# A change to a kernel

A Trainium2 kernel in raw Bass. Each change is traced through the code before it is run; then its result is given, and at the end why.

## The inputs

From the reference program:

~~~python
D_MODEL = 2048
BATCH = 1
SEQ = 256
DEPTH = 2
EPS = 1e-6
LRU_HEADS = 12
LRU_HEAD_DIM = 128
LRU_WIDTH = LRU_HEADS * LRU_HEAD_DIM
CONV_WIDTH = 4
LRU_C = 8.0
DIL_PATTERNS = ((128, 1), (512, 4), (2048, 16))
N_DIL = 3
ATT_HEADS_PER_GROUP = 4
ATT_HEAD_DIM = 128
ATT_HEADS = N_DIL * ATT_HEADS_PER_GROUP
ATT_WIDTH = ATT_HEADS * ATT_HEAD_DIM
ATT_OUT = ATT_HEADS_PER_GROUP * ATT_HEAD_DIM
EVEN_SIZES = (LRU_WIDTH, LRU_WIDTH, ATT_WIDTH, ATT_WIDTH, ATT_WIDTH, ATT_OUT)
EVEN_IN = 2 * LRU_WIDTH + 3 * ATT_WIDTH + ATT_OUT
EVEN_OUT = LRU_WIDTH + ATT_OUT
GLA_HEADS = 4
GLA_DK = 128
GLA_DV = 256
GLA_KW = GLA_HEADS * GLA_DK
GLA_VW = GLA_HEADS * GLA_DV
GLA_RANK = 16
GLA_TAU = 16.0
GLA_CHUNK = 64
SG_GROUPS = 4
SG_GROUP_DIM = 256
SG_WIDTH = SG_GROUPS * SG_GROUP_DIM
SG_CHUNK = 128
ODD_SIZES = (GLA_KW, GLA_KW, GLA_VW, GLA_RANK, GLA_VW, SG_WIDTH, SG_WIDTH, SG_WIDTH)
ODD_IN = 2 * GLA_KW + 2 * GLA_VW + GLA_RANK + 3 * SG_WIDTH
ODD_OUT = GLA_VW + SG_WIDTH
def setup_inputs(seed=0):
    out = dict(first_inputs(seed))
    for name, value in second_inputs(seed + 1).items():
        if name != "x":
            out[name + "_2"] = value
    return out
def setup_inputs(seed=0):
    import zlib
    import numpy as np
    out = dict(_drawn_inputs(seed))
    spreads = {}
    factors = {'hgrn_norm_g_2': 8.0, 'gdn_norm_g_2': 8.0, 'nsa_cmp_pos_2': 6.089}
    for name, (base, spread) in spreads.items():
        noise = np.random.default_rng([zlib.crc32(name.encode()), seed]).standard_normal(out[name].shape)
        drawn = base * np.exp(spread * noise) if base else spread * noise
        out[name] = __import__('jax').numpy.asarray(drawn.astype(out[name].dtype))
    for name, factor in factors.items():
        out[name] = (out[name] * factor).astype(out[name].dtype)
    return out
~~~

## The kernel

This version passes the check below. Parts that the changes do not touch are left out, as marked.

~~~python
from contextlib import ExitStack
import numpy as np
import concourse.bass as bass
from concourse import mybir
F32 = mybir.dt.float32
F32R = mybir.dt.float32r
I32 = mybir.dt.int32
ALU = mybir.AluOpType
ACT = mybir.ActivationFunctionType
AX = mybir.AxisListType
MUL, ADD, SUB, MAX, MIN = ALU.mult, ALU.add, ALU.subtract, ALU.max, ALU.min
D = 2048
# ... lines 13 to 22 left out
C_ID = 0
C_ZERO = 128
C_TRI = 256
# ... lines 26 to 49 left out
def constants():
# ... lines 51 to 53 left out
    for level in range(7):
        h = 1 << level
        parts.append((s // (2 * h) == t // (2 * h)) & (s // h != t // h))
    parts.append(np.full((128, 1), EPS))
    parts.append(np.full((128, 8), -0.5))
    return np.concatenate([np.asarray(x, np.float32) for x in parts], axis=1)
def distances():
    out = []
    big = 1e32
    for dil, most in ((1, 128), (4, 512), (16, 2048), (1, 512)):
        for base, n in ((0, 128), (128, 256)):
            d = base + np.arange(128)[:, None] - np.arange(n)[None, :]
            ok = (d >= 0) & (d <= most) & (d % dil == 0)
            out.append(np.where(ok, d, big))
    for keep in (False, True):
        for base in (0, 128):
            d = base + np.arange(128)[:, None] - (16 * np.arange(15)[None, :] + 31)
            v = (d >= 0) if keep else np.where(d >= 0, d, big)
            out += [v, np.zeros((128, 1))]
    return np.concatenate([np.asarray(x, np.float32) for x in out], axis=1)
def bc(ap, shape):
    return ap.to_broadcast(shape)
def inst(ap, i):
    return ap[:, i * 128:(i + 1) * 128]
def halves(ap):
    return ap.rearrange("p (c n) -> p c n", c=2)
def by_tile(ap):
    return ap.rearrange("p (h a t) -> p a h t", h=4, a=2)
def heads(ap):
    return ap.rearrange("p (h t) -> p h t", t=128)
def later(ap, h):
    return ap.rearrange("p (m n) -> p m n", n=2 * h)[:, :, h:2 * h]
def first(ap, h):
    return ap.rearrange("p (m n) -> p m n", n=2 * h)[:, :, 0:h]
def mixed(a, b, h):
    n = a.shape[1]
    return bass.AP(a.tensor, a.offset, [list(a.ap[0]), [2 * h, n // (2 * h)], [b.offset - a.offset + h, 2], [1, h]])
def packed(ap, h):
    return ap.rearrange("p (m n) -> p m n", n=h)
def skew(n, m):
    for t in range(n + m - 1):
        yield [(s, t - s) for s in reversed(range(m)) if 0 <= t - s < n]
class Bank:
    def __init__(self, i, n, t):
        self.i, self.n, self.t = i, n, t
SHARED = {
# ... lines 100 to 106 stand in the diff
    "gate_dve": ("gate_mu", "gate_u", "gate_v", "gate_w", "gate_y"),
    "gdn_dve": ("gd_bcast", "gd_kb", "gd_l2", "gd_prod", "gd_t0", "gd_tn", "gd_tri", "gd_tt", "gd_unit", "gd_v1", "gd_vb"),
    "gdn_pe": ("gd_lm", "gd_lu", "gd_lT", "gd_new", "gd_newm", "gd_o", "gd_prods", "gd_spread", "gd_ss", "gd_tT", "gd_u0", "gd_u1", "gd_vT"),
}
COUNTED_ON = {name: sem for sem, names in SHARED.items() for name in names}
class Values:
    def __init__(self, nc, ctx):
        self.nc, self.ctx = nc, ctx
        self.sems = {}
        self.value = {}
        self.banks = {}
        self.counted = False
        self.again()
    def again(self):
        self.n = {}
    def sem(self, name):
        if name not in self.sems:
            self.sems[name] = self.ctx.enter_context(self.nc.semaphore(name))
        return self.sems[name]
    def add(self, name, by, key):
        sem = COUNTED_ON.get(name, name)
        self.n[sem] = self.n.get(sem, 0) + by
        self.value[(name, *key)] = (sem, self.n[sem])
        return sem, self.n[sem]
class Blank:
    def op(self, *args, **kw):
        return self
    activation = tensor_tensor = tensor_scalar = scalar_tensor_tensor = tensor_copy = reciprocal = op
    tensor_reduce = copy_predicated = tensor_tensor_scan = memset = preload_act_table_set = op
    matmul = transpose = dma_start = wait_ge = then_inc = op
def whole(n):
    return -(-n // 128) * 128
class Memory:
    def __init__(self, nc, ctx, a):
        self.nc, self.ctx, self.a = nc, ctx, a
        sb = self.sb
        self.raw = [sb(f"raw{i}", [128, TILE])[:, :] for i in range(NRAW)]
        self.hi = [sb(f"whi{i}", [128, HALF], F32R)[:, :] for i in range(NSPLIT)]
        self.lo = [sb(f"wlo{i}", [128, HALF], F32R)[:, :] for i in range(NSPLIT)]
        self.x = sb("xres", [128, 2, D])
        self.xx = sb("xx", [128, 2, 16, 256], F32R)
        self.xhi, self.xlo = self.xx[:, 0, :, :], self.xx[:, 1, :, :]
        self.cst = sb("cst", [128, whole(C_N)])
# ... lines 150 to 154 left out
        self.ident = self.cst[:, C_ID:C_ID + 128]
# ... lines 156 to 174 left out
    def lev(self, level):
        return self.cst[:, C_LEV + level * 128:C_LEV + (level + 1) * 128]
# ... lines 177 to 215 left out
    def layer3(self, own):
# ... lines 217 to 232 left out
        self.l3_dt = take(1536)
# ... lines 234 to 293 left out
    def wait_ge(self, *event):
        if event not in self.k.value:
            assert not self.k.counted, event
            return
        name, n = self.k.value[event]
        if self.seen.get(name, 0) < n:
            self.seen[name] = n
            self.e.wait_ge(self.k.sem(name), n)
    def up(self, name, *key, frees=()):
        self.last = self.k.add(name, 1, key)
        for b in frees:
            self.k.value["free", b.i, b.n] = self.last
        return self.k.sem(self.last[0]), 1
# ... lines 307 to 317 left out
    def bank(self, *key):
        return self.k.banks[key]
# ... lines 320 to 371 left out
class Sync(Lane):
# ... lines 373 to 382 left out
    def program(self):
# ... lines 384 to 401 left out
        for i, (tt, n0, n1) in enumerate(((0, 0, 2), (0, 2, 4), (1, 0, 2), (1, 2, 3), (1, 3, 4))):
            ns = slice(n0 * 512, n1 * 512)
# ... lines 404 to 406 left out
class Pool(Lane):
# ... lines 408 to 441 left out
    def post_root(self, norm, src, nbs, gpost, loaded):
        self.rsqrt(1, norm, 0)
        for nb in nbs:
            if nb == 3:
                self.rsqrt(1, norm, 1)
            ns = slice(nb * 512, (nb + 1) * 512)
# ... lines 448 to 451 left out
    def inverse_masks(self, H):
        m = self.m
        for level in range(1, 7):
            if level == 1:
                self.wait_ge("gd_l2", H)
            else:
                self.wait_ge("gd_lm", H, level - 1)
            self.e.tensor_tensor(heads(m.l3_dt[:, 0:512]), heads(m.l3_mx[:, 512:1024]),
                                 bc(m.lev(level).unsqueeze(1), [128, 4, 128]), MUL).then_inc(*self.up("gd_mask", H, level))
# ... lines 461 to 505 left out
class Scalar(Lane):
    def split(self, i):
# ... lines 508 to 517 left out
        self.e.activation(m.hi[i % NSPLIT][:, 0:w], m.raw[t % NRAW][:, off:off + w], ACT.Copy).then_inc(*self.up("hi", i))
# ... lines 519 to 528 left out
    def x_hi(self, norm, i, gain):
# ... lines 530 to 532 left out
        for j in range(2):
            c = 2 * i + j
            self.e.activation(m.xhi[:, c, :], b.t[:, j * 256:(j + 1) * 256], ACT.Copy, scale=gain(c)).then_inc(
# ... lines 536 to 590 left out
    def x_hi2(self, norm, i, tt, name):
# ... lines 592 to 594 left out
        for j in range(2):
            c = 2 * i + j
            self.e.activation(m.xhi[:, c, tt * 128:(tt + 1) * 128], b.t[:, j * 128:(j + 1) * 128], ACT.Copy,
# ... lines 598 to 619 left out
    def turn(self, tag, c0, nch, read):
        m, e = self.m, self.e
        for c in range(0, nch, 2):
# ... lines 623 to 625 left out
            e.activation(m.xhi[:, c0 + c:c0 + c + 2, :], halves(b.t), ACT.Copy).then_inc(*self.up("turn_hi", tag, c))
            yield
    def to_lhs(self, tag, src, c, n, *events):
# ... lines 629 to 631 left out
        self.e.activation(m.xhi[:, c:c + n, :], src, ACT.Copy).then_inc(*self.up("lhs_hi", tag, c))
    def evict(self, out, tag, nb, q, scale=None, func=ACT.Copy):
# ... lines 634 to 638 left out
    def out_part(self, tag, part, ks, dst=None, last=False, first=True, norm=None, held=False):
        m, e = self.m, self.e
        for nb in range(2 if held else 4):
            self.proj(len(ks))
            ns = slice(nb * 512, (nb + 1) * 512)
            for tt in range(2):
                xs = (m.x if dst is None else dst)[:, tt, ns]
                if dst is not None and first:
                    self.wait_ge("acc", tag, part, nb)
                    b = self.bank("acc", tag, part, nb, tt)
                    e.activation(xs, b.t, ACT.Copy).then_inc(*self.up("evicted", tag, nb, tt, frees=[b]))
# ... lines 650 to 662 left out
    def decayed(self, tag, g):
        m, e = self.m, self.e
        for now in skew(9, 3):
            for s, it in now:
                h = 1 << max(it - 1, 0)
                if s == 0 and 0 < it < 8:
# ... lines 669 to 671 left out
                    e.activation(m.l3_y[it % 2].rearrange("p (m c n) -> p m c n", c=2, n=h),
                                 mixed(m.l3_s[:, 0:512], m.l3_t[:, 512:1024], h), ACT.Copy).then_inc(
                        *self.up("da_y", tag, it))
                if s == 2 and it in (6, 7):
# ... lines 676 to 679 left out
                    for j in range(128 // h):
                        ps, ts = slice(j * h, j * h + h), slice((j ^ 1) * h, (j ^ 1) * h + h)
                        e.activation(dst[ps, :, ts], src[ps, :, ts], ACT.Copy).then_inc(
                            *self.up("da_block", tag, it, j, frees=[b] if j + 1 == 128 // h else ()))
                if s == 2 and it == 8:
                    self.wait_ge("da_mm", tag, 8)
                    b = self.bank("da_mm", tag, 8)
                    e.activation(m.l3_hc, b.t, ACT.Copy).then_inc(*self.up("da_cross", tag, frees=[b]))
            yield
        for tt in range(2):
# ... lines 690 to 692 left out
            e.activation(m.l3_ho[:, tt, :], b.t, ACT.Copy).then_inc(*self.up("da_out", tag, tt, frees=[b]))
# ... lines 694 to 752 left out
        R, I, TH = m.l1_r, m.l1_i, m.l1_xa
# ... lines 754 to 796 left out
    def attention1(self):
        m, e = self.m, self.e
        for t in range(8 * 2 + 5):
# ... lines 800 to 804 left out
            if t >= 5 and t % 2 == 1 and (t - 5) // 2 < 8:
# ... lines 806 to 813 left out
                e.activation(pt[:, 0:w], b.t[:, 0:w], ACT.Copy).then_inc(*self.up("l1_moved", it, 0, frees=[b]))
                if n > 4:
                    b = self.bank("l1_pT", it, 1)
                    e.activation(pt[:, 512:n * 128], b.t[:, 0:(n - 4) * 128], ACT.Copy).then_inc(
# ... lines 818 to 860 left out
    def gla_attention(self):
# ... lines 862 to 874 left out
        e.activation(Ac[:, :], b.t, ACT.Copy).then_inc(*self.up("da_cross", "gla", frees=[b]))
        yield
        for tt in range(2):
            for g in range(0, 4, 2):
# ... lines 879 to 881 left out
                e.activation(o[:, tt, g * 256:(g + 2) * 256], b.t, ACT.Copy).then_inc(
# ... lines 883 to 940 left out
        for H in range(2):
# ... lines 942 to 985 left out
    def block_tokens(self, dst, tag, nb, z=None):
# ... lines 987 to 990 left out
        for tt in range(2):
            if z is not None:
                self.wait_ge("conv", 1, z, 3, 3)
            self.evict(dst[:, tt, :], tag, nb, tt, self.m.cell(2, "scale_x2")[:, tt:tt + 1],
                       ACT.Silu if tag == "l3_g" else ACT.Copy)
    def conv(self, H, parts=(0, 1, 2)):
        m, e = self.m, self.e
        for part in parts:
            dst = m.l3_qk[:, 4 * part:4 * part + 4, :] if part < 2 else m.l3_vt
            for c0 in (0, 2):
                for ch in (c0, c0 + 1):
# ... lines 1002 to 1006 left out
                    e.activation(dst[:, ch, :], m.l3_z[:, part * 4 + ch, 0:256], ACT.Copy,
                                 scale=m.c("gdn_conv", part * 8 + H * 4 + ch)).then_inc(*self.up("conv0", H, part, ch))
# ... lines 1009 to 1014 left out
    def silu_part(self, H, part):
# ... lines 1016 to 1018 left out
        self.e.activation(p, p, ACT.Silu).then_inc(*self.up("gd_silu", H, part))
    def gdn(self, H):
        m, e = self.m, self.e
        qk, sm, DT, Tm, Tt, U = m.l3_qk, m.l3_sm, m.l3_dt, m.l3_tm, m.l3_tt, m.l3_mx
# ... lines 1023 to 1027 left out
        if H == 0:
# ... lines 1029 to 1031 left out
            e.activation(bsv, b.t[:, 0:128].rearrange("p (a n) -> p a n", a=2)[:, :, 0:16], ACT.Copy).then_inc(
# ... lines 1033 to 1047 left out
        if H == 0:
            yield
            self.wait_ge("small_sum")
            b = self.bank("small_sum")
            e.activation(sm[:, :, 24:32], b.t[:, 0:16].rearrange("p (a n) -> p a n", a=2), ACT.Copy).then_inc(
                *self.up("small", 5, frees=[b]))
            yield
        for now in skew(4, 3):
            for s, g in now:
                dst = DT[:, (g % 3) * 512:(g % 3) * 512 + 512]
                if s == 0:
                    x2 = qk[:, 2 * g:2 * g + 2, :].rearrange("p c n -> p (c n)")
                    self.wait_ge("gd_silu", H, g // 2)
                    if g >= 3:
                        self.wait_ge("gd_unit", H, g - 3)
                    e.activation(dst, x2, ACT.Square).then_inc(*self.up("gd_sq", H, g))
                if s == 2:
                    self.wait_ge("gd_ss", H, g)
                    b = self.bank("gd_ss", H, g)
                    e.activation(dst, b.t, ACT.Ln, bias=m.cst[:, C_EPS:C_EPS + 1]).then_inc(
                        *self.up("gd_ln", H, g, frees=[b]))
                    self.wait_ge("gd_ln", H, g)
                    e.activation(dst, dst, ACT.Exp, scale=-0.5).then_inc(*self.up("gd_root", H, g))
            yield
        for now in skew(4, 3):
            yield
        self.wait_ge("gd_kb", H, 3)
        e.activation(DT, DT, ACT.Exp).then_inc(*self.up("gd_decay", H))
        yield
        for now in skew(8, 2):
            yield
        yield
        for g in range(2):
            self.wait_ge("gd_tT", H, g)
            b = self.bank("gd_tT", H, g)
            e.activation(Tm[:, g * 512:(g + 1) * 512], b.t, ACT.Copy).then_inc(*self.up("gd_tm", H, 0, g, frees=[b]))
        for level in range(1, 7):
            yield
            w = 1 << level
            if level == 1:
                self.wait_ge("gd_tm", H, 0, 1)
            else:
                self.wait_ge("gd_tt", H, level - 1)
            e.activation(DT[:, 512:1024].rearrange("p (m c n) -> p m c n", c=2, n=w), mixed(Tm[:, 512:1024], Tt[:, 0:512], w),
                         ACT.Copy).then_inc(*self.up("gd_mix", H, level))
            self.wait_ge("gd_lm", H, level)
# ... lines 1094 to 1099 stand in the diff
        e.activation(U[:, 0:512], b.t, ACT.Copy).then_inc(*self.up("gd_u", H, 0, frees=[b]))
        yield
        yield
        self.wait_ge("gd_u1", H)
        b = self.bank("gd_u1", H)
        e.activation(U[:, 512:1024], b.t, ACT.Copy).then_inc(*self.up("gd_u", H, 1, frees=[b]))
        self.f.add("mid")
        yield
        for tt in range(2):
            self.wait_ge("gd_o", H, tt)
            b = self.bank("gd_o", H, tt)
            e.activation(m.l3_vb[:, tt, :], b.t, ACT.Copy).then_inc(*self.up("gd_out", H, tt, frees=[b]))
        yield from self.headnorm(f"gd{H}", m.l3_vb, 4, 128, DT, ("gd_out", H, 1))
        self.ends(f"gd{H}")
    def hgrn_gates(self, g):
        f = self.m.l3_f[g]
        self.wait_ge("scaled", "l3_f", g, 1)
        self.e.activation(f, f, ACT.Sigmoid).then_inc(*self.up("hg_sig", g))
    def hgrn(self, g):
        m, e = self.m, self.e
        if g == 0:
            self.hgrn_gates(0)
        yield
        yield
        yield from self.decayed(f"hg{g}", g)
        yield
        yield from self.headnorm(f"hg{g}", m.l3_ho, 4, 128, m.l3_hsq, ("da_out", f"hg{g}", 1))
        if g == 0:
            self.hgrn_gates(1)
        self.ends(f"hg{g}")
        if g:
            yield from self.turn("l3_o1", 4, 4, lambda c: ("acc", "l3_v", 1))
    def layer4(self):
        m, e = self.m, self.e
        for tag, dst in (("l4_vs", m.l4_vs), ("l4_vw", m.l4_vw)):
            self.proj(4)
            if tag == "l4_vs":
                self.wait_all("f0")
                self.wait_ge("rstd", "x4")
            for tt in range(2):
                self.evict(dst[:, tt, :], tag, 0, tt, m.cell(2, "rs", "x4")[:, tt:tt + 1])
            if tag == "l4_vs":
                self.proj(4)
# ... lines 1143 to 1152 left out
        e.activation(m.l4_gl[:, :, :], b.t[:, 0:128].rearrange("p (a n) -> p a n", a=2)[:, :, 0:48], ACT.Copy).then_inc(
# ... lines 1154 to 1175 left out
    def compress(self):
        m, e = self.m, self.e
        for which in range(2):
# ... lines 1179 to 1189 left out
            if which == 0:
                e.activation(m.l4_kcm[:, 0:60], b.t[:, 0:60], ACT.Copy).then_inc(*self.up("cmp_kc", frees=[b]))
            else:
                self.wait_ge("l4_zero")
                e.activation(m.l4_vcm[0:15, :], b.t[0:15, :], ACT.Copy).then_inc(*self.up("cmp_vc", frees=[b]))
    def attention4(self):
        m, e = self.m, self.e
        for t in range(32 * 2 + 5):
            if t >= 6 and t % 2 == 0 and (t - 6) // 2 < 32:
# ... lines 1199 to 1202 left out
                e.activation(m.l4_q[:, h, qt * 128:(qt + 1) * 128], b.t[:, 0:128], ACT.Copy).then_inc(
                    *self.up("l4_o", it, frees=[b]))
                self.f.add(("o", it))
            if t >= 5 and t % 2 == 1 and (t - 5) // 2 < 32:
# ... lines 1207 to 1214 left out
                e.activation(pt[:, 0:w], b.t[:, 0:w], ACT.Copy).then_inc(*self.up("l4_moved", it, 0, frees=[b]))
                b = self.bank("l4_pT", it, 1)
                e.activation(pt[0:15, 512:640], b.t[0:15, 0:128], ACT.Copy).then_inc(*self.up("l4_moved", it, 1, frees=[b]))
# ... lines 1218 to 1230 left out
    def turned(self, tag, i, nb, half):
        m = self.m
        yield
        for tt in range(2):
# ... lines 1235 to 1238 left out
            self.e.activation(m.f_hh[:, 4 * i:4 * i + 4, tt * 128:(tt + 1) * 128], b.t.rearrange("p (c n) -> p c n", c=4),
                              ACT.Copy).then_inc(*self.up("f_hi", tag, nb, tt))
            yield
    def ffn(self, layer):
# ... lines 1243 to 1246 left out
        for half, blocks in enumerate((range(0, 6), range(6, 11))):
# ... lines 1248 to 1261 left out
            for nb in range(4):
# ... lines 1263 to 1267 left out
                for tt in range(2):
                    ms = m.f_m[:, tt, nb * 512:(nb + 1) * 512]
                    b = self.bank("acc", "down" + tag, half, nb, tt)
                    if half == 0:
                        e.activation(ms, b.t, ACT.Copy).then_inc(*self.up("f_m0", tag, nb, tt, frees=[b]))
# ... lines 1273 to 1289 left out
class Vector(Lane):
    def split(self, i):
# ... lines 1292 to 1295 left out
        self.e.tensor_tensor(m.lo[i % NSPLIT][:, 0:w], m.raw[t % NRAW][:, off:off + w],
                             m.hi[i % NSPLIT][:, 0:w].bitcast(F32), SUB).then_inc(*self.up("lo", i))
# ... lines 1298 to 1308 left out
    def x_lo(self, norm, i, gain):
# ... lines 1310 to 1312 left out
        for j in range(2):
            c = 2 * i + j
            self.e.scalar_tensor_tensor(out=m.xlo[:, c, :], in0=b.t[:, j * 256:(j + 1) * 256], scalar=gain(c),
                                        in1=m.xhi[:, c, :].bitcast(F32), op0=MUL, op1=SUB).then_inc(
                *self.up("xlo", norm, c, frees=[b] if j else ()))
    def diag(self, norm, r, *event):
        m = self.m
        self.wait_ge(*event)
        for tt in range(2):
            self.e.tensor_scalar(m.sq[:, tt * 128:(tt + 1) * 128], m.ident, r[:, tt:tt + 1], None, MUL).then_inc(
# ... lines 1323 to 1359 left out
    def entry_final(self):
# ... lines 1361 to 1378 left out
        for half in range(2):
            for nb in (2 * half, 2 * half + 1):
                ns = slice(nb * 512, (nb + 1) * 512)
# ... lines 1382 to 1412 left out
    def x_lo2(self, norm, i, tt, name):
# ... lines 1414 to 1416 left out
        for j in range(2):
            c = 2 * i + j
            s = slice(tt * 128, (tt + 1) * 128)
            self.e.scalar_tensor_tensor(out=m.xlo[:, c, s], in0=b.t[:, j * 128:(j + 1) * 128], scalar=m.c(name, c),
                                        in1=m.xhi[:, c, s].bitcast(F32), op0=MUL, op1=SUB).then_inc(
# ... lines 1422 to 1507 left out
    def turn(self, tag, c0, nch):
        m = self.m
        for c in range(0, nch, 2):
            self.wait_ge("turn_hi", tag, c)
            b = self.bank("turn", tag, c)
            s = slice(c0 + c, c0 + c + 2)
            self.e.tensor_tensor(m.xlo[:, s, :], halves(b.t), m.xhi[:, s, :].bitcast(F32), SUB).then_inc(
                *self.up("turn_lo", tag, c, frees=[b]))
            yield
    def to_lhs(self, tag, src, c, n):
        m = self.m
        self.wait_ge("lhs_hi", tag, c)
        self.e.tensor_tensor(m.xlo[:, c:c + n, :], src, m.xhi[:, c:c + n, :].bitcast(F32), SUB).then_inc(
# ... lines 1521 to 1535 left out
    def gain(self, dst, nb, tt, norm, gpost, loaded):
        ns = slice(nb * 512, (nb + 1) * 512)
# ... lines 1538 to 1540 left out
    def post(self, src, norm, tag, nb, tt, gain="gain"):
        m = self.m
        ns = slice(nb * 512, (nb + 1) * 512)
# ... lines 1544 to 1575 left out
    def gated_norm(self, tag, o, gb, n, sq):
# ... lines 1577 to 1589 left out
        for tt in range(2):
# ... lines 1591 to 1593 left out
            for h in range(4):
                hs = slice(h * 128, (h + 1) * 128)
                t = e.scalar_tensor_tensor(out=gate[:, tt, hs], in0=o[:, tt, hs], scalar=r[:, h:h + 1], in1=gate[:, tt, hs],
# ... lines 1597 to 1600 left out
    def decayed(self, tag, g):
        m, e = self.m, self.e
        S, T, C, At = m.l3_s, m.l3_t, m.l3_c, m.l3_ha
        ident, strict = (m.cst[:, c:c + 128] for c in (C_ID, C_TRI - 1))
        four = lambda ap: bc(ap.unsqueeze(1), [128, 4, 128])
        D, at = m.l3_d, 0
        for now in skew(9, 3):
            for s, it in now[::-1]:
                if s == 0 and it > 1:
# ... lines 1610 to 1615 left out
                    if it < 8:
                        a, b, i, j = first(S, w), later(T, w), slice(0, n), slice(0, n)
                    else:
                        a, b, i, j = first(S[:, 0:512], w), later(T[:, 512:1024], w), slice(0, n // 2), slice(n // 2, n)
# ... lines 1620 to 1622 left out
                if s == 2 and it == 0:
                    self.wait_ge("da_mm", tag, 0, 1)
                    b0, b1 = (self.bank("da_mm", tag, 0, tt) for tt in range(2))
                    e.tensor_tensor(heads(At[:, 0:512]), heads(b0.t), four(ident), MUL).then_inc(
                        *self.up("da_diag", tag, frees=[b0]))
                    e.copy_predicated(heads(C), four(ident.bitcast(I32)), heads(b1.t)).then_inc(
# ... lines 1629 to 1719 left out
    def lru(self):
        m, e = self.m, self.e
        R, I, TH, xa, xc, ga = m.l1_r, m.l1_i, m.l1_xa, m.l1_xa, m.l1_xc, m.l1_ga
# ... lines 1723 to 1739 left out
        for g in range(3):
            g4 = slice(4 * g, 4 * g + 4)
# ... lines 1742 to 1749 left out
            e.tensor_tensor(th, th, m4, SUB).then_inc(*self.up("l1_half", g))
# ... lines 1751 to 1841 left out
    def gla_attention(self):
# ... lines 1843 to 1848 left out
        e.tensor_tensor(chunks(x0)[:, :, 1:4, :], chunks(b)[:, :, 1:4, :], bc(chunks(b)[:, :, 0:3, 63:64], [128, 4, 3, 64]),
                        SUB)
# ... lines 1851 to 1853 left out
        e.tensor_tensor(pairs(x2, 64)[:, :, 0:64], ref, B[:, :, 0:64], SUB)
        e.tensor_tensor(pairs(x2, 64)[:, :, 64:128], B[:, :, 64:128], ref, SUB).then_inc(*self.up("gla_diff", 1))
# ... lines 1856 to 1867 left out
        for n in range(2):
            for g in range(2):
# ... lines 1870 to 1876 left out
                ts = slice(64 * n, 128)
# ... lines 1878 to 1881 left out
            if n == 0:
                B = pairs(b, 128)
                ref = bc(B[:, :, 127:128], [128, 4, 128])
                e.tensor_tensor(pairs(x0, 128)[:, :, 0:128], ref, B[:, :, 0:128], SUB)
                e.tensor_tensor(pairs(x0, 128)[:, :, 128:256], B[:, :, 128:256], ref, SUB).then_inc(
# ... lines 1887 to 1895 left out
    def gla(self):
# ... lines 1897 to 1911 left out
        e.scalar_tensor_tensor(out=b[:, :], in0=b[:, :], scalar=0.0, in1=at[:, :], op0=MIN, op1=SUB).then_inc(
# ... lines 1913 to 1917 left out
        for h in range(4):
            hs = slice(h * 256, (h + 1) * 256)
            e.tensor_tensor_scan(b[:, hs], at[:, hs], at[:, hs], 0.0, ADD, ALU.bypass).then_inc(*self.up("gla", "cum", h))
# ... lines 1921 to 1931 left out
        for tt in range(2):
# ... lines 1933 to 1940 left out
            e.tensor_tensor(z, z, bc(mu.unsqueeze(2), [128, 4, 256]), SUB).then_inc(*self.up("gate_mu", tt, 2))
# ... lines 1942 to 1980 left out
    def layer3(self):
# ... lines 1982 to 1984 left out
        e.tensor_tensor(e1, lgt, lgt, SUB).then_inc(*self.up("lb", 0))
# ... lines 1986 to 1990 left out
        e.tensor_tensor(lb, e1, e1, SUB).then_inc(*self.up("lb", 3))
        self.wait_ge("lb", 3)
        e.tensor_scalar(oml, lb, -1.0, 1.0, MUL, ADD).then_inc(*self.up("lb", 4))
        for H in range(2):
# ... lines 1995 to 2052 left out
    def conv(self, H, parts=(0, 1, 2)):
        m, e = self.m, self.e
        for part in parts:
            dst = m.l3_qk[:, 4 * part:4 * part + 4, :] if part < 2 else m.l3_vt
            for c0 in (0, 2):
                for j in range(1, 4):
                    for ch in (c0, c0 + 1):
                        d = dst[:, ch, :]
                        if j == 1:
                            self.wait_ge("conv0", H, part, ch)
# ... lines 2063 to 2072 left out
    def start_inverse(self, H, tt):
        m, e = self.m, self.e
        L4 = m.l3_lt.rearrange("p (h b t) -> p h b t", h=4, b=3)
        T = m.l3_tt[:, tt * 512:(tt + 1) * 512].rearrange("p (h t) -> p h t", h=4)
        self.wait_ge("gd_prod", H, 3)
        e.tensor_tensor(T, L4[:, :, tt * 2, :], bc(m.lev(0).unsqueeze(1), [128, 4, 128]), MUL).then_inc(
            *self.up("gd_t0", H, tt, 0))
        self.wait_ge("gd_t0", H, tt, 0)
        e.tensor_tensor(T, bc(m.ident.unsqueeze(1), [128, 4, 128]), T, SUB).then_inc(*self.up("gd_t0", H, tt, 1))
    def gdn(self, H):
        m, e = self.m, self.e
        qk, sm, DT, LT, AT, kb, vb, Mx = m.l3_qk, m.l3_sm, m.l3_dt, m.l3_lt, m.l3_at, m.l3_kb, m.l3_vb, m.l3_mx
        Tm, Tt = m.l3_tm, m.l3_tt
# ... lines 2086 to 2122 left out
        for now in skew(4, 3):
            for s, g in now:
                if s == 2:
                    x2 = qk[:, 2 * g:2 * g + 2, :].rearrange("p c n -> p (c n)")
                    self.wait_ge("gd_root", H, g)
                    e.scalar_tensor_tensor(out=x2, in0=x2, scalar=SQ if g < 2 else 1.0,
                                           in1=DT[:, (g % 3) * 512:(g % 3) * 512 + 512], op0=MUL, op1=MUL).then_inc(
                        *self.up("gd_unit", H, g))
            yield
        for now in skew(4, 3):
            for s, h in now:
                if s == 0:
                    w = (h % 2) * 512
                    lb_, bb_ = Mx[:, w:w + 256], Mx[:, w + 256:w + 512]
                    self.wait_ge("small_v", "ld")
                    if h >= 2:
                        self.wait_ge("gd_spread", H, h - 2)
                    e.tensor_copy(lb_.rearrange("p (a n) -> p a n", a=2), bc(sm[:, :, hd + h:hd + h + 1], [128, 2, 128]))
                    e.tensor_copy(bb_.rearrange("p (a n) -> p a n", a=2),
                                  bc(sm[:, :, 8 + hd + h:9 + hd + h], [128, 2, 128])).then_inc(*self.up("gd_bcast", H, h))
                if s == 2:
                    d = h * 384
                    bk = self.bank("gd_spread", H, h)
                    self.wait_ge("gd_spread", H, h)
                    self.wait_ge("small", 5)
                    self.wait_ge("gd_unit", H, 3)
                    e.tensor_scalar(DT[:, d:d + 256], bk.t[:, 0:256], sm[:, 0, 24 + hd + h:25 + hd + h], 0.0, SUB, MIN)
                    e.tensor_scalar(DT[:, d + 256:d + 384], bk.t[:, 128:256], sm[:, 1, 24 + hd + h:25 + hd + h], 0.0, SUB,
                                    MIN)
                    e.tensor_tensor(kb[:, h * 256:(h + 1) * 256], qk[:, 4 + h, :], bk.t[:, 256:512], MUL).then_inc(
                        *self.up("gd_kb", H, h, frees=[bk]))
            yield
        yield
        self.wait_ge("gd_decay", H)
        d4 = DT.rearrange("p (h b t) -> p h b t", h=4, b=3)
        for bi in (0, 2):
            e.tensor_tensor(d4[:, :, bi, :], d4[:, :, bi, :], bc(m.tri.unsqueeze(1), [128, 4, 128]), MUL).then_inc(
                *self.up("gd_tri", H, bi))
        self.wait_ge("gd_tri", H, 2)
        for now in skew(8, 2):
            for s, i in now:
                if s == 1:
                    h, w = i % 4, i // 4
                    bk = self.bank("gd_prods", H, i)
                    self.wait_ge("gd_prods", H, i)
                    e.tensor_tensor((LT if w == 0 else AT)[:, h * 384:h * 384 + 384], bk.t[:, 0:384],
                                    DT[:, h * 384:h * 384 + 384], MUL).then_inc(*self.up("gd_prod", H, i, frees=[bk]))
                    if i in (4, 6):
                        self.start_inverse(H, (i - 4) // 2)
                    if i == 7:
                        b = self.bank("gd_lT", H)
                        self.wait_ge("gd_lT", H)
                        e.tensor_tensor(Mx[:, 512:1024].rearrange("p (h t) -> p h t", h=4),
                                        b.t.rearrange("p (h t) -> p h t", h=4),
                                        LT.rearrange("p (h b t) -> p h b t", h=4, b=3)[:, :, 0, :], ADD).then_inc(
# ... lines 2178 to 2206 stand in the diff
        e.tensor_tensor(vb[:, 1, :], vb[:, 1, :], bk.t, SUB).then_inc(*self.up("gd_v1", H, frees=[bk]))
        yield
        self.f.add("mid")
        yield
        yield from self.gated_norm(f"gd{H}", vb, m.l3_gn[:, 128:256], 2 + H, DT)
        self.ends(f"gd{H}")
    def hgrn(self, g):
        m, e = self.m, self.e
        f, F = m.l3_f[g], m.l3_d
        tiles = lambda ap: ap.rearrange("p (a h t) -> p a h t", a=2, h=4)
        lb, oml = m.cell(8, "lb_b"), m.cell(8, "lb_o")
        tag = f"hg{g}"
        before = "gd1" if g == 0 else "hg0"
        self.wait_ge("hg_sig", g)
        self.wait_ge("lb", 4)
        self.wait_ge("end", "act", before)
        self.wait_ge("end", "pe", before)
        self.wait_ge("l3_o", 0 if g else 3, 1)
        for h in range(4):
            hh = g * 4 + h
            e.tensor_scalar(tiles(F)[:, :, h, :],
                            f[:, h * 256:(h + 1) * 256].rearrange("p (a t) -> p a t", a=2), oml[:, hh:hh + 1],
                            lb[:, hh:hh + 1], MUL, ADD).then_inc(*self.up("hg", g, "f", h))
        yield
        self.wait_ge("hg", g, "f", 3)
        self.wait_ge("scaled", "l3_q", g, 1)
        e.tensor_scalar(m.l3_s, F, -1.0, 1.0, MUL, ADD)
        e.tensor_tensor(tiles(m.l3_t), by_tile(m.l3_q[g]), tiles(F), MUL).then_inc(*self.up("da_up", tag, 1))
        yield
        yield from self.decayed(tag, g)
        yield
        yield from self.gated_norm(tag, m.l3_ho, m.l3_gn[:, 0:128], g, m.l3_hsq)
        self.ends(tag)
        if g:
            yield from self.turn("l3_o1", 4, 4)
    def layer4(self):
        m, e = self.m, self.e
        self.proj(4)
        for i, (tag, dst) in enumerate((("l4_kc", m.l4_kc), ("l4_vc", m.l4_vc), ("l4_ks", m.l4_ks), ("l4_kw", m.l4_kw))):
            for q in range(2):
                self.proj(2)
                if (i, q) == (0, 0):
                    self.entered()
# ... lines 2250 to 2352 left out
    def turned(self, tag, i, nb):
        m = self.m
        yield
        for tt in range(2):
            hs = m.f_hh[:, 4 * i:4 * i + 4, tt * 128:(tt + 1) * 128]
            b = self.bank("f_T", tag, nb, tt)
            self.wait_ge("f_hi", tag, nb, tt)
            self.e.tensor_tensor(m.f_hl[:, 4 * i:4 * i + 4, tt * 128:(tt + 1) * 128],
                                 b.t.rearrange("p (c n) -> p c n", c=4), hs.bitcast(F32), SUB).then_inc(
# ... lines 2362 to 2404 left out
class Tensor(Lane):
# ... lines 2406 to 2418 left out
    def mm(self, out, l, r, start=True, stop=True):
        return self.e.matmul(out, l, r, start=start, stop=stop, skip_group_check=True)
# ... lines 2421 to 2433 left out
        self.mm(b[tt].t, a, wh, start=first, stop=False)
        self.mm(b[tt].t, a, wl, start=False, stop=False)
        return self.mm(b[tt].t, c, wh, start=False, stop=last)
# ... lines 2437 to 2539 left out
    def x_turn(self, norm, i, *event):
# ... lines 2541 to 2543 left out
        for j in range(2):
            c = 2 * i + j
            for tt in range(2):
                t = self.e.transpose(b.t[:, j * 256 + tt * 128:j * 256 + tt * 128 + 128],
                                     m.x[:, tt, c * 128:(c + 1) * 128], m.ident)
        t.then_inc(*self.up("normed", norm, i))
    def entry_tile(self, norm, tag, tt, parts):
        m = self.m
        for i in parts:
            b = self.take("ps", "normed", norm, i, tt)
            self.wait_ge("x_post", tag, i // 2, tt)
            for j in range(2):
                c = 2 * i + j
                t = self.e.transpose(b.t[:, j * 128:(j + 1) * 128], m.x[:, tt, c * 128:(c + 1) * 128], m.ident)
# ... lines 2558 to 2625 left out
    def turn(self, tag, src, nch, *event):
        m = self.m
        for c in range(0, nch, 2):
            b = self.take("ps", "turn", tag, c)
            self.wait_ge(*event)
            for i in range(2):
                for tt in range(2):
                    t = self.e.transpose(b.t[:, i * 256 + tt * 128:i * 256 + tt * 128 + 128],
                                         src[:, tt, (c + i) * 128:(c + i + 1) * 128], m.ident)
            t.then_inc(*self.up("turn", tag, c))
            yield
    def small_first(self, n, event, *source):
# ... lines 2638 to 2640 left out
        for tt in range(2):
            t = self.e.transpose(b.t[:, tt * 64:tt * 64 + n], m.sq[0:n, tt * 128:(tt + 1) * 128], m.ident[0:n, 0:n])
# ... lines 2643 to 2652 left out
    def decayed(self, tag, g):
        m = self.m
        S, T, q, v, C, At = m.l3_s, m.l3_t, m.l3_q[g], m.l3_v[g], m.l3_c, m.l3_ha
        hs = lambda h: slice(h * 128, (h + 1) * 128)
        for now in skew(9, 3):
            for s, it in now:
                if s == 1 and it == 0:
                    self.wait_ge("da_up", tag, 1)
                    for tt in range(2):
                        b = self.take("ps", "da_mm", tag, 0, tt)
                        for h in range(4):
                            t = self.mm(b.t[:, hs(h)], inst(S, 4 * tt + h), inst(q, 2 * h + tt), start=h == 0)
                        t.then_inc(*self.up("da_mm", tag, 0, tt))
                if s == 1 and 0 < it < 8:
                    b = self.take("ps", "da_mm", tag, it)
                    self.wait_ge("da_y", tag, it)
                    for h in range(4):
                        t = self.mm(b.t[:, hs(h)], inst(m.l3_y[it % 2], h), mixed(inst(S, 4 + h), inst(T, h), 1 << (it - 1)),
                                    start=h == 0)
                    t.then_inc(*self.up("da_mm", tag, it))
                if s == 1 and it == 8:
                    b = self.take("ps", "da_mm", tag, 8)
                    self.wait_ge("da_up", tag, 8)
                    for h in range(4):
                        t = self.mm(b.t[:, hs(h)], inst(S, h), inst(T, 4 + h), start=h == 0)
                    t.then_inc(*self.up("da_mm", tag, 8))
                if s == 2 and it == 8:
                    b = self.take("ps", "da_ct", tag)
                    self.wait_ge("da_block", tag, 7, 1)
                    for h in range(4):
                        t = self.e.transpose(b.t[:, hs(h)], inst(C, h), m.ident)
# ... lines 2684 to 2686 left out
        for tt in range(2):
# ... lines 2688 to 2691 left out
            for h in range(4):
                t = self.mm(b.t[:, hs(h)], inst(At, 4 * tt + h), v[:, tt, hs(h)], start=h == 0, stop=tt == 0)
                if tt:
                    t = self.mm(b.t[:, hs(h)], inst(m.l3_hc, h), v[:, 0, hs(h)], start=False)
# ... lines 2696 to 2749 left out
    def attention1(self):
        m = self.m
        for t in range(8 * 2 + 5):
# ... lines 2753 to 2766 left out
            if t >= 4 and t % 2 == 0 and (t - 4) // 2 < 8:
# ... lines 2768 to 2771 left out
                for i in range(n):
                    tr = self.e.transpose(b[i // 4].t[:, (i % 4) * 128:(i % 4) * 128 + 128],
                                          m.l1_s[it % 4][:, i * 128:(i + 1) * 128], m.ident)
                tr.then_inc(*self.up("l1_pT", it))
# ... lines 2776 to 2813 left out
    def gla_attention(self):
# ... lines 2815 to 2818 left out
        for n, (l, r) in enumerate(((x1, x0), (x2, x2), (x0, x0))):
            yield
            self.wait_ge("gla_mul", n)
            for g in range(0, 8 if n < 2 else 4, 4):
                bk = self.take("ps", "da_mm", "gla", n, g)
                for i in range(4):
                    x, y = (g + i, g + i) if n < 2 else (2 * (g + i), 2 * (g + i) + 1)
                    t = self.mm(bk.t[:, i * 128:(i + 1) * 128], inst(l, x), inst(r, y), start=i == 0)
# ... lines 2827 to 2831 left out
        for tt in range(2):
            for g in range(0, 4, 2):
                bk = self.take("ps", "da_o", "gla", tt, g)
                for i in range(2):
                    hd = g + i
                    out = bk.t[:, i * 256:(i + 1) * 256]
                    t = self.mm(out, inst(At, hd * 2 + tt), v[:, tt, hd * 256:(hd + 1) * 256], start=i == 0, stop=tt == 0)
                    if tt == 1:
                        t = self.mm(out, inst(Ac, hd), v[:, 0, hd * 256:(hd + 1) * 256], start=False)
# ... lines 2841 to 2886 left out
        for H in range(2):
# ... lines 2888 to 2925 left out
    def conv(self, H, parts=(0, 1, 2)):
# ... lines 2927 to 2932 left out
    def gdn(self, H):
        m, tr = self.m, self.e.transpose
        qk, sm, LT, AT, kb, vb, Mx, Tm, Tt = (m.l3_qk, m.l3_sm, m.l3_lt, m.l3_at, m.l3_kb, m.l3_vb, m.l3_mx, m.l3_tm,
                                              m.l3_tt)
        hs = lambda h: slice(h * 128, (h + 1) * 128)
# ... lines 2938 to 2945 left out
        for hh in range(0, 4, 2):
            bk = self.take("ps", "gd_vT", H, hh)
            self.wait_ge("gd_silu", H, 2)
            for i in range(2):
                for tt in range(2):
                    t = tr(bk.t[:, (i * 2 + tt) * 128:(i * 2 + tt + 1) * 128],
                           m.l3_vt[:, hh + i, tt * 128:(tt + 1) * 128], m.ident)
# ... lines 2953 to 2962 left out
        for now in skew(4, 3):
            for s, g in now:
                if s == 1:
                    bk = self.take("ps", "gd_ss", H, g)
                    self.wait_ge("gd_sq", H, g)
                    self.mm(bk.t, m.one, m.l3_dt[:, (g % 3) * 512:(g % 3) * 512 + 512]).then_inc(*self.up("gd_ss", H, g))
            yield
        for now in skew(4, 3):
            for s, h in now:
                if s == 1:
                    w = (h % 2) * 512
                    lb_, bb_ = Mx[:, w:w + 256], Mx[:, w + 256:w + 512]
                    bk = self.take("ps", "gd_spread", H, h)
                    self.wait_ge("gd_bcast", H, h)
                    self.mm(bk.t[:, 0:256], lb_[:, 0:128], m.cst[:, C_TRI:C_TRI + 256])
                    self.mm(bk.t[:, 0:256], lb_[:, 128:256], m.cst[:, C_ZERO:C_ZERO + 256], start=False)
                    for tt in range(2):
                        t = self.mm(bk.t[:, 256 + tt * 128:384 + tt * 128], bb_[:, hs(tt)], m.ident, start=False)
                    t.then_inc(*self.up("gd_spread", H, h))
            yield
        yield
        for now in skew(8, 2):
            for s, i in now:
                if s == 0:
                    h, w = i % 4, i // 4
                    kT = qk[:, 4 + h, :]
                    rhs = kb[:, h * 256:(h + 1) * 256] if w == 0 else qk[:, h, :]
                    bk = self.take("ps", "gd_prods", H, i)
                    self.wait_ge("gd_kb", H, 3)
                    self.mm(bk.t[:, 0:256], kT[:, 0:128], rhs)
                    self.mm(bk.t[:, 256:384], kT[:, 128:256], rhs[:, 128:256], start=False).then_inc(
                        *self.up("gd_prods", H, i))
                    if i == 6:
                        bk = self.take("ps", "gd_lT", H)
                        self.wait_ge("gd_prod", H, 3)
                        for h in range(4):
                            t = tr(bk.t[:, hs(h)], LT[:, h * 384 + 256:h * 384 + 384], m.ident)
                        t.then_inc(*self.up("gd_lT", H))
            yield
        for g in range(2):
            bk = self.take("ps", "gd_tT", H, g)
            self.wait_ge("gd_t0", H, 1, 1)
            for i in range(4):
# ... lines 3006 to 3012 stand in the diff
            self.wait_ge("gd_mask", H, level)
            if level == 1:
                self.wait_ge("gd_tm", H, 0, 1)
            else:
                self.wait_ge("gd_tn", H, level - 1)
            for h in range(4):
                t = self.mm(bk.t[:, hs(h)], inst(LM, h), mixed(inst(Tm, h), inst(Tt, 4 + h), w), start=h == 0)
            t.then_inc(*self.up("gd_lm", H, level))
            yield
            self.wait_ge("gd_mx", H, level)
            bk = self.take("ps", "gd_newm", H, level)
# ... lines 3024 to 3034 stand in the diff
            t = self.mm(bk.t[:, hs(h)], inst(Tt, h), vb[:, 0, hs(h)], start=h == 0)
        t.then_inc(*self.up("gd_u0", H))
        yield
        bk = self.take("ps", "gd_lu", H)
        self.wait_ge("gd_u", H, 0)
        for h in range(4):
            t = self.mm(bk.t[:, hs(h)], LT[:, h * 384 + 128:h * 384 + 256], Mx[:, hs(h)], start=h == 0)
        t.then_inc(*self.up("gd_lu", H))
        yield
        bk = self.take("ps", "gd_u1", H)
        self.wait_ge("gd_v1", H)
        for h in range(4):
            t = self.mm(bk.t[:, hs(h)], inst(Tt, 4 + h), vb[:, 1, hs(h)], start=h == 0)
        t.then_inc(*self.up("gd_u1", H))
        yield
        for tt in range(2):
            bk = self.take("ps", "gd_o", H, tt)
            self.wait_ge("gd_u", H, 1)
            for h in range(4):
                d = h * 384
                if tt == 0:
                    t = self.mm(bk.t[:, hs(h)], AT[:, d:d + 128], Mx[:, hs(h)], start=h == 0)
                else:
                    self.mm(bk.t[:, hs(h)], AT[:, d + 128:d + 256], Mx[:, hs(h)], start=h == 0, stop=False)
                    t = self.mm(bk.t[:, hs(h)], AT[:, d + 256:d + 384], Mx[:, 512 + h * 128:640 + h * 128], start=False)
            t.then_inc(*self.up("gd_o", H, tt))
        self.f.add("mid")
        yield
        for i in range(6):
            yield
        self.ends(f"gd{H}")
    def hgrn(self, g):
        m = self.m
        for i in range(2):
            yield
        yield from self.decayed(f"hg{g}", g)
        yield
        for i in range(6):
            yield
        self.ends(f"hg{g}")
        if g:
            yield from self.turn("l3_o1", m.l3_o[1], 4, "l3_o", 1, 1)
# ... lines 3077 to 3132 left out
    def attention4(self):
        m = self.m
        for t in range(32 * 2 + 5):
            if t >= 5 and t % 2 == 1 and (t - 5) // 2 < 32:
                it = (t - 5) // 2
                h, qt = it // 2, it % 2
                gs = slice(h // 4 * 128, (h // 4 + 1) * 128)
# ... lines 3140 to 3152 left out
            if t >= 4 and t % 2 == 0 and (t - 4) // 2 < 32:
# ... lines 3154 to 3157 left out
                for i in range(2 * (it % 2 + 1)):
                    self.e.transpose(b0.t[:, i * 128:(i + 1) * 128], s[:, i * 128:(i + 1) * 128], m.ident)
                self.e.transpose(b1.t[0:15, 0:128], s[:, 512:527], m.ident).then_inc(*self.up("l4_pT", it))
# ... lines 3161 to 3174 left out
    def turned(self, tag, nb):
        m = self.m
        yield
        for tt in range(2):
            b = self.take("ps", "f_T", tag, nb, tt)
            self.wait_ge("f_h", tag, nb, tt)
            for i in range(4):
                t = self.e.transpose(b.t[:, i * 128:(i + 1) * 128],
                                     m.f_t[(2 * nb + tt) % 4][:, i * 128:(i + 1) * 128], m.ident)
# ... lines 3184 to 3267 left out
def arrange(i):
# ... lines 3269 to 3277 left out
    def cols(v):
        return v.reshape(-1, 128).T
# ... lines 3280 to 3317 left out
    c = {"ev_norm": cols(f["ev_norm"][0]), "ev_conv_w": cols(f["ev_conv_w"][0]), "ev_conv_b": cols(f["ev_conv_b"][0]),
# ... lines 3319 to 3324 left out
         "pos0": f["nsa_cmp_pos_2"][0, 0].T, "pos1": f["nsa_cmp_pos_2"][0, 1].T,
# ... lines 3326 to 3340 left out
~~~

## The check

Each version is built for the chip and then run in the instruction-level simulator with its race detector on. The run must end, and the outputs must be finite and agree with the reference within bounds. A version can fail by a data race, a semaphore race, a deadlock, NaN or inf, wrong values, a read of memory that it has not written, or a refusal by the build. The simulator fills memory that was never written with NaN and refuses most reads of bytes that still belong to an earlier tile.

## Change 1, to the kernel above

~~~diff
--- before.py
+++ after.py
@@ -100,7 +100,7 @@
     "lru_act": ("l1_r", "l1_i", "l1_tanh", "l1_ln", "l1_a", "l1_root", "lam_exp", "lam_ln", "l1_exp"),
     "gates_act": ("l2_gelu_u", "l2_gelu_v", "l2_silu_g", "gla_gate", "gd_gate", "hg_gate", "hg_sig", "gla_exp", "gla_ln",
                   "hg_ln", "lb_exp"),
-    "gdn_act": ("gd_mix", "gd_decay", "gd_ln", "gd_mx", "gd_out", "gd_root", "gd_silu", "gd_sq", "gd_tm", "gd_u", "conv0"),
+    "gdn_act": ("gd_mix", "gd_decay", "gd_ln", "gd_mx", "gd_nm", "gd_out", "gd_root", "gd_silu", "gd_sq", "gd_tm", "gd_u", "conv0"),
     "copied_act": ("l2_al", "l3_small", "l4_small", "l4_gl", "cmp_kc", "cmp_silu", "cmp_vc", "small"),
     "head_squares": ("hn_sq", "gate_sq"),
     "lru_dve": ("l1_conv", "l1_half", "l1_iu", "l1_neg", "l1_scan", "l1_u", "l1_y", "l1_zero", "lam", "lb"),
@@ -1094,6 +1094,9 @@
             b = self.bank("gd_lm", H, level)
             e.activation(U[:, 0:512], b.t, ACT.Copy).then_inc(*self.up("gd_mx", H, level, frees=[b]))
             yield
+            self.wait_ge("gd_newm", H, level)
+            b = self.bank("gd_newm", H, level)
+            e.activation(DT[:, 1024:1536], b.t, ACT.Copy).then_inc(*self.up("gd_nm", H, level, frees=[b]))
         yield
         self.wait_ge("gd_u0", H)
         b = self.bank("gd_u0", H)
@@ -2178,29 +2181,28 @@
                             *self.up("gd_l2", H, frees=[b]))
             yield
         yield
-        a, b = slice(0, 512), slice(512, 1024)
+        a, b, Nm = slice(0, 512), slice(512, 1024), DT[:, 1024:1536]
+        yield
         for level in range(1, 7):
-            yield
             yield
             w = 1 << level
             two = lambda ap: ap.rearrange("p (m c n) -> p m c n", c=2, n=w)
-            bk = self.bank("gd_newm", H, level)
             if level == 1:
                 self.wait_ge("gd_tm", H, 0, 1)
-            self.wait_ge("gd_newm", H, level)
+            self.wait_ge("gd_nm", H, level)
             if level < 6:
-                T, P = mixed(Tm[:, a], Tt[:, b], w), two(bk.t)
+                T, P = mixed(Tm[:, a], Tt[:, b], w), two(Nm)
             else:
-                T, P = later(Tt[:, b], w), later(bk.t, w)
-            e.tensor_tensor(T, T, P, SUB).then_inc(*self.up("gd_tn", H, level, frees=[bk]))
+                T, P = later(Tt[:, b], w), later(Nm, w)
+            e.tensor_tensor(T, T, P, SUB).then_inc(*self.up("gd_tn", H, level))
             bk = self.bank("gd_new", H, level)
+            yield
             self.wait_ge("gd_new", H, level)
             if level < 6:
                 T, P = mixed(Tm[:, b], Tt[:, a], w), two(bk.t)
             else:
                 T, P = later(Tt[:, a], w), later(bk.t, w)
             e.tensor_tensor(T, T, P, SUB).then_inc(*self.up("gd_tt", H, level, frees=[bk]))
-        yield
         yield
         bk = self.bank("gd_lu", H)
         self.wait_ge("gd_lu", H)
@@ -3006,7 +3008,7 @@
                 t = tr(bk.t[:, hs(i)], inst(Tt, g * 4 + i), m.ident)
             t.then_inc(*self.up("gd_tT", H, g))
         yield
-        LM, Two = m.l3_dt[:, 0:512], m.l3_dt[:, 512:1024]
+        LM, Two, Nm = (m.l3_dt[:, i * 512:i * 512 + 512] for i in range(3))
         for level in range(1, 7):
             w = 1 << level
             bk = self.take("ps", "gd_lm", H, level)
@@ -3024,11 +3026,12 @@
             for h in range(4):
                 t = self.mm(bk.t[:, hs(h)], inst(Two, h), inst(Mx, h), start=h == 0)
             t.then_inc(*self.up("gd_newm", H, level))
+            yield
+            self.wait_ge("gd_nm", H, level)
             bk = self.take("ps", "gd_new", H, level)
             for h in range(4):
-                t = self.mm(bk.t[:, hs(h)], inst(Mx, h), inst(Two, h), start=h == 0)
+                t = tr(bk.t[:, hs(h)], inst(Nm, h), m.ident)
             t.then_inc(*self.up("gd_new", H, level))
-            yield
         bk = self.take("ps", "gd_u0", H)
         self.wait_ge("gd_tt", H, 6)
         for h in range(4):
~~~

### Trace

1. Hunks in order.
   - SHARED: "gd_nm" joins the names counted on semaphore gdn_act.
   - Scalar.gdn: after the second yield of each level, a wait on gd_newm and a Copy of that bank into DT[:, 1024:1536]. It raises gd_nm and frees the bank.
   - Vector.gdn: yields move. gd_tn now waits for gd_nm and reads Nm in SBUF instead of the bank, and no longer frees it. A yield stands between gd_tn and gd_tt.
   - Tensor.gdn: Nm names the third 512 columns of l3_dt.
   - Tensor.gdn, level loop: the yield moves ahead of gd_new, a wait on gd_nm is added, and gd_new becomes four transposes of Nm instead of four matmuls.

2. Is the value the same? By the Trainium skill's page on TensorE, a matmul gives lhsT.T @ rhs. So gd_newm, "inst(Two, h), inst(Mx, h)", is Two^T Mx. The old gd_new, "inst(Mx, h), inst(Two, h)", is Mx^T Two, exactly the transpose head by head. The new `tr(bk.t[:, hs(h)], inst(Nm, h), m.ident)` transposes head h's 128x128 block into the same columns. The algebra agrees.

3. Space and shapes. `self.l3_dt = take(1536)` gives columns 0 to 1535. LM is 0:512, Two 512:1024, Nm 1024:1536, all inside. For level 1, w=2: mixed(Tm[:, a], Tt[:, b], 2) has dims 128, 128, 2, 2, and two(Nm) is 512 split into m=128, c=2, n=2, which is equal. For level 6, w=64: later(Nm, 64) is [128, 4, 64], as is later(Tt[b], 64). Nothing is out of bounds.

4. Operand legality. ScalarE reads PSUM and writes SBUF, as its gd_mx copy does. VectorE takes two SBUF inputs, both starting at partition 0, so the different-quadrant hazard does not arise. PE transposes an SBUF block into PSUM. The dtype of l3_dt rests on take, whose body is left out; DT meets Tt, Tm and sm in ordinary F32 expressions, with no bitcast anywhere on it, which fits F32.

5. Can the first Nm write (level 1) hit decay data still being read in DT? The last reader of columns 1152:1536 is gd_prod i=7 (h=3: 3*384=1152). After it, VectorE issues gd_l2 at i=7, also counted on gdn_dve, which increments later. Pool's mask 1 waits `gd_l2`; PE's gd_lm 1 waits gd_mask 1; Scalar waits gd_lm 1, then gd_newm 1, before the Copy. The chain orders prod 7 before the write.

6. Can the Nm write of level L+1 overrun the readers of level L? The readers are gd_tn L (VectorE) and the transposes gd_new L (PE). gd_tt L waits gd_new L and is issued after gd_tn L on VectorE, whose queue is FIFO and whose semaphore is shared, so gd_tt's count includes gd_tn's. Scalar's gd_mix L+1 has `self.wait_ge("gd_tt", H, level - 1)`, which comes before the next Nm write. For L=1, 3 and 5 the chain is the same. After level 6, gd_u0 waits gd_tt 6, and gd_u, gd_v1, gd_o and gd_out follow before headnorm takes DT. Those writes come after both readers.

7. VectorE lost its direct wait on gd_newm. gd_tn L writes the Tm[a]/Tt[b] pattern that PE's gd_lm L read. gd_nm L follows Scalar's wait on gd_newm L, which PE raised after gd_lm L; Scalar also waited gd_lm L itself. So the write is ordered through gd_nm. The gd_tt write pattern is read by gd_mix L, earlier than gd_mx, gd_newm and gd_new, so that closes too.

8. Two and Mx reuse. Both are now read only by gd_newm L. gd_mix L+1 waits gd_tt L, behind gd_new L, behind gd_nm L, behind gd_newm L. gd_mx L+1 comes later on Scalar. That is safe with room to spare.

9. Semaphore counts. gd_nm is raised by Scalar only, like the other printed gdn_act names (gd_mix, gd_mx, gd_u and conv0 among them). The add order is the issue order, and ScalarE is strict FIFO. Values per level rise by 3: mix, mx, nm. A wait for nm at value v can be met only by Scalar's v-th increment. In SHARED the name is present, so no new semaphore is allocated.

10. PSUM banks. The gd_newm bank is freed by gd_nm's `frees=[b]` and by nothing else; the gd_tn line dropped its own. Take order stays lm, newm, new. Between gd_newm and gd_new, PE waits at `self.wait_ge("gd_nm", H, level)` for Scalar's read of the newm bank. The bank taken for gd_new is guarded by its own free event. Bank-conflict grounds are absent.

11. Do the yields still line up? Counting slots from the start of skew(8, 2), whose nine yields are common to the lanes:
    - PE: gd_tT at 9, lm1 at 10, newm1 at 11, new1 and lm2 at 12, newm2 at 13; level 6 has newm6 at 21, then new6 and u0 at 22, lu at 23.
    - Scalar: gd_tm at 10, mix1 and mx1 at 11, nm1 at 12, mix2 and mx2 at 13; mx6 at 21, nm6 at 22, then the yield, u0 at 23.
    - Vector: two yields reach 11, tn1 at 12, tt1 at 13, tn2 at 14; tn6 at 22, tt6 at 23, lu at 24.
    
    Total yields per lane are unchanged (Vector 1+1+12+1 = 15 against 1+12+1+1 = 15, if the preceding yield is counted in both).

12. Deadlock inside that pattern? new1 (PE 12) waits nm1 (Scalar 12), which waits newm1 (PE 11). lm2 (PE 12) waits tn1 (Vector 12), which waits nm1. mix2 (Scalar 13) waits tt1 (Vector 13), which waits new1 (PE 12). One backward case: u0 (PE 22) waits gd_tt 6, Vector 23. Before the change u0 stood at PE 22 and tt6 at Vector 22. So PE in slot 22 waits for Vector's slot 23, and any filler Vector runs at the end of slot 22 must not wait for filler PE runs at the end of slot 22.

13. Does step 12's case bite? The scheduler that puts filler between yields, and the filler itself, are left out. If filler is emitted at each yield and Vector's slot-22 filler needs a PE product from the same slot, a cycle forms. A projection's lo split on VectorE feeds PE rather than the reverse, and evictions of a projection ordinarily trail. Printed lines show filler as proj calls and milestones such as `self.f.add("mid")`, none tied to a gdn slot. No cycle is shown, but this stays the open risk.

14. Weighing. Values, shapes, Nm lifetime, counts and bank frees close on printed lines. The riskiest new access is Scalar's write of DT[:, 1024:1536], closed at first by Pool's `self.wait_ge("gd_l2", H)` and later by gd_mix's wait on gd_tt. The remaining doubt is the u0/tt6 slot skew with unseen filler. The forecast is that the version passes.

Verdict before the run: it passes the check (chance of passing: 83 in 100).

### Result

The version passed the check. It also gave the right result on a Trainium2 chip.

## Why change 1 passed

A near version failed with a data race:

~~~text
PsumBankConflict: PSUM bank conflict (core 0): Activation READ(ps6) and the earlier DVE READ(ps6) both use PSUM bank 6, partitions 0-31, and nothing orders them: the earlier instruction is DVE instruction #897 and engine Activation is only synchronized with DVE instructions through #894.
Prior Instruction I-25046 : DVE TensorTensor wait:S[gdn_pe]>=23 out=[dt.float32@l3_set+13184:[[20864, 128], [4, 128], [1538, 2], [1, 2]]] in=[dt.float32@l3_set+13184:[[20864, 128], [4, 128], [1538, 2], [1, 2]], dt.float32@ps6_set:[[512, 128], [1, 512]]] op=AluOpType.subtract  update:S[gdn_dve]++1
[cut]
~~~

From that version to this one:

~~~diff
--- before.py
+++ after.py
@@ -1096,5 +1096,6 @@
             yield
             self.wait_ge("gd_newm", H, level)
-            e.activation(DT[:, 1024:1536], self.bank("gd_newm", H, level).t, ACT.Copy).then_inc(*self.up("gd_nm", H, level))
+            b = self.bank("gd_newm", H, level)
+            e.activation(DT[:, 1024:1536], b.t, ACT.Copy).then_inc(*self.up("gd_nm", H, level, frees=[b]))
         yield
         self.wait_ge("gd_u0", H)
@@ -2181,5 +2182,5 @@
             yield
         yield
-        a, b = slice(0, 512), slice(512, 1024)
+        a, b, Nm = slice(0, 512), slice(512, 1024), DT[:, 1024:1536]
         yield
         for level in range(1, 7):
@@ -2187,14 +2188,13 @@
             w = 1 << level
             two = lambda ap: ap.rearrange("p (m c n) -> p m c n", c=2, n=w)
-            bk = self.bank("gd_newm", H, level)
             if level == 1:
                 self.wait_ge("gd_tm", H, 0, 1)
-            self.wait_ge("gd_newm", H, level)
+            self.wait_ge("gd_nm", H, level)
             if level < 6:
-                T, P = mixed(Tm[:, a], Tt[:, b], w), two(bk.t)
+                T, P = mixed(Tm[:, a], Tt[:, b], w), two(Nm)
             else:
-                T, P = later(Tt[:, b], w), later(bk.t, w)
+                T, P = later(Tt[:, b], w), later(Nm, w)
             e.tensor_tensor(T, T, P, SUB).then_inc(*self.up("gd_tn", H, level))
-            moved, bk = bk, self.bank("gd_new", H, level)
+            bk = self.bank("gd_new", H, level)
             yield
             self.wait_ge("gd_new", H, level)
@@ -2203,6 +2203,5 @@
             else:
                 T, P = later(Tt[:, a], w), later(bk.t, w)
-            e.tensor_tensor(T, T, P, SUB).then_inc(*self.up("gd_tt", H, level, frees=[moved, bk]))
-        yield
+            e.tensor_tensor(T, T, P, SUB).then_inc(*self.up("gd_tt", H, level, frees=[bk]))
         yield
         bk = self.bank("gd_lu", H)
~~~

The easiest place to break is the `gd_newm` bank, which in the near version had two readers. There ScalarE copied it into `DT[:, 1024:1536]` while VectorE subtracted it through `two(bk.t)`. Both waited on `gd_newm` (VectorE at level 1 also on the earlier `gd_tm`), so PE's product ordered each reader but nothing ordered one against the other.

The message fits this. The DVE subtract waits for gdn_pe >= 23. For H=0 the count is 2 gd_vT, 4 gd_ss, 4 gd_spread, 8 gd_prods, 1 gd_lT and 2 gd_tT, making 21; gd_lm makes 22 and gd_newm 23. Step 4 with runs of 2 is level 1. The Activation instruction is cut from the message; the gd_nm Copy is the only Activation instruction shown that reads the gd_newm bank.

The rule is in the message and on the PSUM page: two engines on one bank and quadrant must be ordered, even read against read, and the page measured ScalarE and VectorE reads colliding.

Here `self.wait_ge("gd_nm", H, level)` with `two(Nm)` and `later(Nm, w)` takes VectorE off the bank. ScalarE is its only reader, and `frees=[b]` on gd_nm releases it at the right point. The original kernel had VectorE as the sole reader. Nm's reuse is closed by gd_mix's wait on gd_tt.

The trace in hindsight. The forecast was right. Step 10 decided it: the bank is freed by gd_nm alone and VectorE no longer reads it, while steps 6 and 7 close the reuse of Nm and the lost direct wait on gd_newm. No step's conclusion is false, but step 13 is wrong that the printed milestones are not tied to a gdn slot: `self.f.add("mid")` stands at a fixed place inside gdn on Scalar, Vector and Tensor. Recounted: levels put tn at 10+2L and tt at 11+2L, so tn6 is 22 and tt6 is 23, while PE reaches u0 at 22; Vector's 15 yields match. Step 13 rested on the unseen filler scheduler, and step 4 on the left-out body of `take`. The pass settles the doubt about the u0/tt6 skew for this filler only. Step 10's guard on the bank for gd_new leaned on Tensor's `self.take`, a different function from the memory `take` of step 4, whose body is also left out.

To carry over: when a copy of a PSUM bank is added on ScalarE so that another engine can use the data, check that VectorE either reads the copy and waits for it, and no longer reads the bank, or has its read of the bank ordered with the copy by a wait, and that the increment of the bank's last reader, or of a later compute instruction on that reader's engine, is what frees the bank.
